# Two-layer transformer with gated linear attention, forgetting attention and feed-forward blocks

A Trainium2 kernel in Tile, and a series of changes to it. Each change is traced through the code, then its result is given.

Each of two layers runs a gated linear attention and a forgetting attention over T = 1040 positions, then an output product and a feed-forward block. Products run on the tensor engine with operands split into high and low `F32R` parts, while Vector and Scalar evacuate PSUM and apply norms, gates and softmax. In `fox` a Python loop walks four head pairs in 18 steps each, with key-bias tiles `cb` that receive the diagonal mask one block at a time, and `Work` generators fill the gaps with the next products. Large tiles come from `Slots`, results pass between phases through DRAM tiles such as `mixd`, and some work is put on the list `self.later` to be issued further on. The scheduler derives the waits for data from the accesses in program order and frees a slot only after every accessor of its tile.

## The inputs

The reference program's inputs, by name, type and shape:

~~~text
x: float32 [1, 1024, 1024]
meta_tokens: float32 [16, 1024]
attn_norm: float32 [2, 1024]
w_in: float32 [2, 1024, 3096]
w_alpha_up: float32 [2, 16, 256]
b_alpha: float32 [2, 256]
b_forget: float32 [2, 8]
gla_norm: float32 [2, 512]
fox_norm: float32 [2, 512]
w_out: float32 [2, 1024, 1024]
ffn_norm: float32 [2, 1024]
w_up: float32 [2, 1024, 5632]
conv_w: float32 [2, 3, 5632]
conv_b: float32 [2, 5632]
w_down: float32 [2, 2816, 1024]
final_norm: float32 [1024]
~~~

## The kernel

This version passes the check below. Parts that the changes do not touch are left out, as marked.

~~~python
from contextlib import ExitStack
import numpy as np
import concourse.bass as bass
import concourse.tile as tile
from concourse import mybir
from concourse._compat import with_exitstack
from concourse.masks import make_identity
F32 = mybir.dt.float32
F32R = mybir.dt.float32r
BF16 = mybir.dt.bfloat16
AF = mybir.ActivationFunctionType
ALU = mybir.AluOpType
AX = mybir.AxisListType
PSUM = bass.MemoryType.PSUM
DRAM = bass.MemoryType.DRAM
D = 1024
SEQ = 1024
DEPTH = 2
META = 16
T = META + SEQ
KD = D // 128
NFF = 22
EPS = 1e-6
BIG = 3.0e38
CH = [(0, 400), (400, 384), (784, 256)]
CH_LAST = [(8, 392), (400, 384), (784, 256)]
CH_OUT = [(16, 512), (528, 256), (784, 256)]
CTILES = [(0, 4), (4, 7), (7, 9)]
FT, NT, FIRST = 116, 9, 112
CH_FOX = [(0, 344), (344, 348), (692, 348)]
SCORES = [(0, 460), (460, 464), (924, 116)]
LOW = 924
P_BUFS = 3
NSLOT = 33
M_GK, M_GQ, M_GV, M_GR, M_REM, M_FQ, M_FK, M_FV, M_WO, M_UP = 0, 2, 4, 8, 12, 13, 17, 21, 25, 33
N_M = M_UP + 2 * NFF
V_AN, V_FN, V_BA, V_CW, V_CB, V_GN, V_XN, V_BF = 0, 8, 16, 18, 150, 194, 198, 202
NV = 203
V_FIN = DEPTH * NV
GROUPS, LAST = (("n", 0, 3), ("s", 3, 8), ("r", 11, 4), ("r", 15, 4)), (19, 3)
HALVES, HALVES_LAST, HALVES_OUT = (0, 520, 520), (8, 524, 516), (16, 528, 512)
AHEAD = 4
FIRST_OPS = {2: 2, 7: 5}
NSPLIT = 4
FEED = 2
N_DMA_SUM = 5
class Slots:
# ... lines 48 to 50 left out
    def add(self, pool, n, prefix):
        ids = [(pool, f"{prefix}{i}") for i in range(n)]
        self.free += ids
        return ids
# ... lines 55 to 57 left out
    def get(self, dtype, name, shape=(128, T), first=()):
        id = next((i for i in self.free if i in first), None) or next(i for i in self.free if i not in self.lent)
        self.free.remove(id)
        pool, tag = id
        t = pool.tile(list(shape), dtype, tag=tag, name=name)
        return Slot(t, id)
    def put(self, *slots):
        for s in slots:
            self.free.append(s.id)
class Slot:
    def __init__(self, t, id):
        self.t, self.id = t, id
    def __getitem__(self, i):
        return self.t[i]
class Rings:
# ... lines 73 to 85 left out
    def tile(self, shape, dtype, tag, name, bufs=None):
        key = tag, self.stream
        i = self.next.get(key, 0)
        self.next[key] = i + 1
        ids = self.tags[self.stream][tag]
        return self.pool.tile(shape, dtype, tag=f"w{ids[i % len(ids)]}", name=name)
class PsumTags:
    def __init__(self, tags):
        self.tags = tags
    def tile(self, shape, dtype, tag, name):
        pool, tag, bufs = self.tags[tag]
        return pool.tile(shape, dtype, tag=tag, name=name, bufs=bufs)
class Work:
    def __init__(self):
        self.q, self.left, self.boxes, self.debt = [], 0.0, [], 0.0
# ... lines 101 to 103 left out
    def add(self, gen, cost):
        self.q.append(gen)
        self.left += cost
    def run(self, us):
        us += self.debt
        while us > 0 and self.q:
            try:
                c = next(self.q[0])
                us -= c
                self.left -= c
            except StopIteration:
                self.q.pop(0)
        self.debt = us if self.q else 0.0
    def drain(self):
        self.run(1e9)
        self.debt = 0.0
def mm_us(n):
    return max(n / 2400.0, 0.107) + 0.0025
class Kern:
    def __init__(self, ctx, tc, hT0, wm, wd, vec, wau, out):
# ... lines 124 to 127 left out
        c = ctx.enter_context(tc.tile_pool(name="consts", bufs=1))
        self.vec = c.tile([128, V_FIN + KD + 1], F32, name="vec")
        nc.scalar.dma_start(self.vec[:, 0:V_FIN + KD], vec)
        self.ident = c.tile([128, 128], F32, name="ident")
        make_identity(nc, self.ident[:])
        self.mask = c.tile([128, 128], F32, name="mask")
# ... lines 134 to 136 left out
        self.ones = c.tile([128, 128], F32, name="ones")
# ... lines 138 to 140 left out
        self.wp = Rings(ctx.enter_context(tc.tile_pool(name="w", bufs=1)))
        self.slots = Slots()
        self.slots.add(ctx.enter_context(tc.tile_pool(name="slots", bufs=1)), NSLOT, "s")
        dp = ctx.enter_context(tc.tile_pool(name="dr", bufs=1, space=DRAM))
        self.hd = [dp.tile([128, T], F32, name=f"hd{k}") for k in range(KD)]
        self.mixd = [dp.tile([128, T], F32, name=f"mixd{k}") for k in range(KD)]
        self.ogd = [dp.tile([128, T], F32, name=f"ogd{k}") for k in range(4)]
        self.hm = [dp.tile([128, T], F32, name=f"hm{k}") for k in range(KD)]
        self.actd = [dp.tile([128, T], F32, name=f"actd{j}") for j in range(NFF)]
        self.cd = dp.tile([8, T], F32, name="cd")
        self.later = []
        self.att = False
    def v(self, lyr, off, i=0, rows=slice(None)):
        o = lyr * NV + off + i
        return self.vec[rows, o:o + 1]
    def weights(self, src, slots=None, keep=None, vec=False):
# ... lines 157 to 159 left out
        if slots:
            HI, LO = slots
        for k0 in range(0, nk, 4):
            n = min(4, nk - k0)
            raw = self.wp.tile([128, 4, 128], F32, tag="raw", name="raw", bufs=4)
# ... lines 165 to 167 left out
            elif keep:
                hi, lo = (keep[0].tile([128, 4, 128], F32R, tag=t, name="keep", bufs=b) for t, b in keep[1])
            else:
                hi = self.wp.tile([128, 4, 128], F32R, tag="hi", name="hi")
                lo = self.wp.tile([128, 4, 128], F32R, tag="lo", name="lo")
# ... lines 173 to 178 left out
    def narrow_weights(self, src):
        nc = self.nc
        parts = []
        for k0 in range(0, src.shape[1], 4):
            raw = self.wp.tile([128, 4, 128], F32, tag="raw", name="raw", bufs=4)
            nc.sync.dma_start(raw[:], src[:, k0:k0 + 4, :])
            both = self.wp.tile([128, 4, 128], F32R, tag="hi", name="both")
# ... lines 186 to 189 left out
        return parts
    def stream(self, tiles):
        ahead = None
        for i, (src, f) in enumerate(tiles):
# ... lines 194 to 206 left out
    def unit(self, pp, box, src, ks, xs, c0, n, evac, feed=()):
# ... lines 208 to 218 left out
        ps = pp.tile([128, 512], F32, tag="mm", name="mm")
# ... lines 220 to 228 left out
    def add_tile(self, work, pp, src, xs, chunks, evac, ks=range(KD), w=None, feed=None, vec=False):
        box = {"src": src, "work": work, "vec": vec}
        if w is not None:
            box["w"] = w
        work.boxes.append(box)
        for j, (c0, n) in enumerate(chunks):
            work.add(self.unit(pp, box, src, ks, xs, c0, n, evac, (feed or {}).get(j, ())), len(ks) * 3 * mm_us(n))
    def dense3(self, pp, w, xs, chunks, evac):
        pss = [pp.tile([128, 512], F32, tag="mm", name="mm") for _ in chunks]
        K = len(w)
# ... lines 239 to 244 left out
    def inv_rms(self, out, total, y0, a, count, pin=False, view=lambda x: x):
# ... lines 246 to 255 left out
        nc.vector.scalar_tensor_tensor(out=out, in0=a, scalar=1.5, in1=y0, op0=ALU.add, op1=ALU.mult)
    def rsqrt(self, out, v, y0, a, scale):
        nc = self.nc
        nc.scalar.activation(y0, v, AF.Ln, scale=scale)
# ... lines 260 to 277 left out
    def norm_square(self, nm, h, c0, n, add=None):
# ... lines 279 to 284 left out
        else:
            sq = nm["tp"].tile([128, nm.get("width", 400)], F32, tag="sq", name="sq", bufs=2)
            nc.scalar.activation(sq[:, :n], h, AF.Square)
            (add or nc.gpsimd).tensor_tensor(out=acc, in0=acc, in1=sq[:, :n], op=ALU.add)
    def norm_scale(self, nm, pp, c0, n, tag="mm"):
        nc = self.nc
        r = nm["r"][:, c0:c0 + n]
        if c0 not in nm["done"]:
            nm["done"].add(c0)
            ps = pp.tile([128, 512], F32, tag=tag, name="ssq")
# ... lines 295 to 297 left out
    def norm_root(self, nm, ps, c0, n):
        tp = nm["tp"]
        w = nm.get("width", 400)
        y0 = tp.tile([128, w], F32, tag="y0", name="y0", bufs=1)
        a = tp.tile([128, w], F32, tag="ra", name="ra", bufs=1)
        self.inv_rms(nm["r"][:, c0:c0 + n], ps[:, :n], y0[:, :n], a[:, :n], D, pin=nm.pop("pin", False))
    def split(self, hi, lo, src, scale=None):
        nc = self.nc
        if scale is None:
            nc.scalar.copy(hi, src)
            nc.vector.tensor_tensor(out=lo, in0=src, in1=hi.bitcast(F32), op=ALU.subtract)
        else:
            nc.scalar.mul(hi, src, scale)
            nc.vector.scalar_tensor_tensor(out=lo, in0=src, scalar=scale, in1=hi.bitcast(F32),
                                           op0=ALU.mult, op1=ALU.subtract)
    def stack(self, out, x, again, low):
        nc = self.nc
        hi = out[0:32]
        nc.scalar.copy(hi, x)
        nc.vector.tensor_tensor(out=out[low:low + 32], in0=x, in1=hi.bitcast(F32), op=ALU.subtract)
        nc.scalar.copy(out[again:again + 32], x)
    def log_sigmoid(self, dst, tmp, x, b, one):
        nc = self.nc
        nc.scalar.activation(tmp, x, AF.Abs, bias=b)
        nc.scalar.activation(tmp, tmp, AF.Exp, scale=-1.0)
        nc.scalar.activation(tmp, tmp, AF.Ln, bias=one)
        nc.vector.tensor_scalar(out=dst, in0=x, scalar1=b, scalar2=0.0, op0=ALU.add, op1=ALU.min)
        nc.vector.tensor_tensor(out=dst, in0=dst, in1=tmp, op=ALU.subtract)
    def head(self, tiles, pp, nm, feed):
# ... lines 327 to 333 left out
        for j, (c0, n) in enumerate(CH):
            for t, (src, evac) in enumerate(tiles):
# ... lines 336 to 349 left out
                ps = pp.tile([128, 512], F32, tag=tags[i % 5], name="mm")
# ... lines 351 to 363 left out
                if t == 2:
                    self.flush()
                waiting.append((evac, ps, c0, n))
                if t == (1 if j == 1 else 2):
                    self.norm_scale(nm, pp, c0, n, "tr")
# ... lines 369 to 373 left out
    def gla_products(self, lyr, p, gp, pp, nm, g):
        nc = self.nc
        s = self.slots
        rs = lambda c0, n: self.norm_scale(nm, pp, c0, n)
        g["gk"] = gk = s.get(F32, "gk")
        g["gq"] = gq = s.get(F32, "gq")
        g["gv"] = [s.get(F32, "gv", (128, 8, 128)) for _ in range(2)]
        g["gvm"] = gvm = gp.tile([META, 2, 128], F32, tag="gvm", name="gvm", bufs=2)
        def ev_k(ps, c0, n):
            nc.vector.tensor_tensor(out=gk[:, c0:c0 + n], in0=ps, in1=rs(c0, n), op=ALU.mult)
            if c0 + n == T:
                self.later.append(lambda: self.gla_decay(lyr, p, gp, pp, g))
        def ev_q(ps, c0, n):
            nc.vector.scalar_tensor_tensor(out=gq[:, c0:c0 + n], in0=ps, scalar=0.125, in1=rs(c0, n),
                                           op0=ALU.mult, op1=ALU.mult)
        def ev_v(hh):
            def ev(ps, c0, n):
                vt = gp.tile([128, 400], F32, tag="vt", name="vt", bufs=3)
                nc.vector.tensor_tensor(out=vt[:, :n], in0=ps, in1=rs(c0, n), op=ALU.mult)
                self.later.append(lambda: self.to_natural(pp, vt, c0, n, self.gv_store(g["gv"][hh], gvm, hh)))
            return ev
        W = lambda m: self.wm[lyr, m]
        return [(W(M_GK + p), ev_k), (W(M_GV + 2 * p), ev_v(0)), (W(M_GV + 2 * p + 1), ev_v(1)), (W(M_GQ + p), ev_q)]
    def gv_store(self, gv, gvm, hh):
        nc = self.nc
        def st(t0, nt, src, meta):
            if meta:
                nc.vector.tensor_copy(gvm[:, hh, :], src)
# ... lines 402 to 404 left out
    def to_natural(self, pp, src, c0, n, store):
        nc = self.nc
        t0, t1 = CTILES[[c for c, _ in CH].index(c0)]
        tr = pp.tile([128, 4, 128], F32, tag="tr", name="tr")
# ... lines 409 to 417 left out
    def gla_decay(self, lyr, p, gp, pp, g):
        nc = self.nc
        rem, gk = g["rem"], g["gk"]
        A = gp.tile([128, T], F32, tag="A", name="A")
        B = gp.tile([128, T], F32, tag="B", name="B")
        for c0, n in CH:
            z = pp.tile([128, 512], F32, tag="S", name="z")
# ... lines 425 to 436 left out
        g["dec"] = dec = gp.tile([128, 16], F32, tag="dec", name="dec", bufs=2)
# ... lines 438 to 440 left out
    def gla_steps(self, lyr, p, gp, pp, g, fill):
        nc = self.nc
        gk, gq, gv, gvm, dec = g["gk"], g["gq"], g["gv"], g["gvm"], g["dec"]
        S = None
        tail = []
        for (c0, n), (t0, t1) in zip([(0, META), (META, 384)] + CH[1:], [(0, 1), (1, 4)] + CTILES[1:]):
            nt = t1 - t0
            rows = META if t0 == 0 else 128
            kd = gp.tile([128, 3, 128], F32, tag="kd", name="kd", bufs=2)
            tr = pp.tile([128, 4, 128], F32, tag="tr", name="tr")
# ... lines 451 to 456 left out
            o = [pp.tile([128, 4, 128], F32, tag=("av", "tr")[hh], name="o") for hh in range(2)]
            us = []
            ub = {}
            for j, r0, r1, c in chunks:
                if r0 not in ub:
                    ub[r0] = pp.tile([128, 4, 128], F32, tag="S", name="u")
# ... lines 463 to 470 left out
            for u, (j, r0, r1, c) in zip(us, chunks):
                Sn = gp.tile([128, 128], F32, tag="St", name="St", bufs=8)
# ... lines 473 to 477 left out
                S = Sn
# ... lines 479 to 486 left out
            for hh in range(2):
                ps = o[hh][:rows, :nt, :]
                sq = gp.tile([128, 3, 128], F32, tag="osq", name="osq")
                nc.scalar.activation(sq[:rows, :nt, :], ps, AF.Square)
                vv = gp.tile([128, 3], F32, tag="ovv", name="ovv", bufs=2)
                nc.vector.tensor_reduce(out=vv[:rows, :nt], in_=sq[:rows, :nt, :], axis=AX.X, op=ALU.add)
                y0 = gp.tile([128, 3], F32, tag="oy", name="oy", bufs=2)[:rows, :nt]
                a = gp.tile([128, 3], F32, tag="oa", name="oa", bufs=2)[:rows, :nt]
                self.inv_rms(y0, vv[:rows, :nt], y0, a, 128)
                on = gp.tile([128, 3, 128], F32, tag="on", name="on", bufs=2)
# ... lines 497 to 500 left out
            for hh in range(2):
                tr = pp.tile([128, 4, 128], F32, tag="tr", name="tr")
                for j in range(nt):
                    nc.tensor.transpose(tr[:, j, :rows], ons[hh][:rows, j, :], self.ident[:rows, :rows])
                og = gp.tile([128, 384], F32, tag="og", name="og", bufs=2)
# ... lines 506 to 510 left out
    def fox_products(self, lyr, p, work, sp, pp, nm, q):
# ... lines 512 to 519 left out
        q["Vm"] = Vm = self.vmp.tile([FT, 2, 2, 64], F32R, tag="Vm", name="Vm", bufs=2)
        lo, hi = slice(0, 64), slice(64, 128)
        def ev_q(ps, c0, n):
            cs = slice(c0, c0 + n)
            t = sp.tile([128, 400 if self.vt_bufs == 3 else 348], F32, tag="vt", name="qt", bufs=self.vt_bufs)[:, :n]
# ... lines 525 to 530 left out
        def ev_k(ps, c0, n):
            cs = slice(c0, c0 + n)
            t = sp.tile([128, 400 if self.vt_bufs == 3 else 348], F32, tag="vt", name="kt", bufs=self.vt_bufs)[:, :n]
# ... lines 534 to 540 left out
        def natural(vt, c0, n):
            t0 = 3 * [c for c, _ in CH_FOX].index(c0)
            tr = pp.tile([128, 4, 128], F32, tag="tr", name="tr")
# ... lines 544 to 547 left out
            for e in range(2):
                d = slice(64 * e, 64 * e + 64)
                self.split(V[e][:FT, t0:t0 + nt, 0, :], V[e][:FT, t0:t0 + nt, 1, :], tr[:FT, :nt, d])
                if nt < 3:
                    self.split(Vm[:, e, 0, :], Vm[:, e, 1, :], tr[:FT, 2, d])
        def ev_v(ps, c0, n):
            vt = sp.tile([128, 400 if self.vt_bufs == 3 else 348], F32, tag="vt", name="vt", bufs=self.vt_bufs)
            nc.vector.tensor_tensor(out=vt[:, :n], in0=ps, in1=rs(c0, n), op=ALU.mult)
            self.later.append(lambda: natural(vt, c0, n))
        for m, ev in ((M_FQ + p, ev_q), (M_FK + p, ev_k), (M_FV + p, ev_v)):
            self.add_tile(work, pp, self.wm[lyr, m], xs, CH_FOX, ev)
    def fox_free(self, q):
        self.slots.put(*q["qA"], *q["kA"], *q["kL"], *q["V"])
    def gr_products(self, lyr, h, work, ap, pp, nm, dst=None):
        nc = self.nc
        def ev(ps, c0, n):
            og = ap.tile([128, 348], F32, tag="gog", name="gog", bufs=2)
            nc.sync.dma_start(og[:, :n], self.ogd[h][:, c0:c0 + n])
            e = ap.tile([128, 348], F32, tag="ge", name="ge", bufs=1)
            x = ap.tile([128, 348], F32, tag="vt", name="gx", bufs=self.vt_bufs)[:, :n]
            nc.vector.tensor_tensor(out=x, in0=ps, in1=nm["r"][:, c0:c0 + n], op=ALU.mult)
            e, og = e[:, :n], og[:, :n]
            y = ap.tile([128, 348], F32, tag="gy", name="gy", bufs=1)[:, :n]
            nc.vector.tensor_scalar(out=e, in0=x, scalar1=-87.0, scalar2=None, op0=ALU.max)
            nc.scalar.activation(e, e, AF.Exp, scale=-1.0)
            nc.scalar.activation(y, e, AF.Ln, bias=self.ones[:, 0:1])
            nc.scalar.activation(y, y, AF.Exp, scale=-1.0)
            nc.vector.tensor_tensor(out=og, in0=x, in1=og, op=ALU.mult)
            def refine():
                nc.vector.scalar_tensor_tensor(out=e, in0=e, scalar=1.0, in1=y, op0=ALU.add, op1=ALU.mult)
                nc.vector.scalar_tensor_tensor(out=y, in0=e, scalar=-2.0, in1=y, op0=ALU.add, op1=ALU.mult)
                to = x if dst is None else dst[:, c0:c0 + n]
                nc.vector.scalar_tensor_tensor(out=to, in0=y, scalar=-1.0, in1=og, op0=ALU.mult, op1=ALU.mult)
                if dst is None:
                    nc.gpsimd.dma_start(self.mixd[h][:, c0:c0 + n], x)
            def behind():
                with self.tc.issue_after(self.scored.ins):
                    refine()
            self.later.append(behind)
        self.add_tile(work, pp, self.wm[lyr, M_GR + h], nm["x"], CH_FOX if dst is None else CH_FOX[::-1], ev)
    @staticmethod
    def rows_of(i):
        return FT if i else FIRST
    @staticmethod
    def start_of(i):
        return FIRST + FT * (i - 1) if i else 0
    def fox_scores(self, e, i, q, cb, den, ap, pp):
        nc = self.nc
        rows = self.rows_of(i)
        kend = self.start_of(i) + rows
        qs = slice(kend - rows, kend)
        m = ap.tile([128, 3], F32, tag="m", name="m", bufs=4)
        Ps = []
        for c0, n in SCORES:
            if c0 >= kend:
                break
            k1 = min(c0 + n, kend)
            n = k1 - c0
            S = pp.tile([128, 512], F32, tag="S", name="S")
            nc.tensor.matmul(S[:rows, :n], q["qA"][e][:, qs], q["kA"][e][:, c0:k1], start=True, stop=False)
            nc.tensor.matmul(S[:rows, :n], q["qA"][e][:, qs], q["kL"][e][:, c0:k1], start=False, stop=True)
            ci = len(Ps)
            if ci == 0:
                P = ap.tile([128, LOW], F32, tag="P", name="P", bufs=P_BUFS)
            elif ci == 2:
                P = ap.tile([FT, FT], F32, tag="Ps", name="Ps", bufs=2)
            x = P[:rows, c0:k1] if ci < 2 else P[:rows, :n]
            self.scored = nc.vector.tensor_tensor_reduce(out=x, in0=S[:rows, :n], in1=cb[:rows, c0:k1],
                                                         scale=1.0, scalar=(BIG if ci == 0 else m[:rows, ci - 1:ci]),
                                                         op0=ALU.add, op1=ALU.min, accum_out=m[:rows, ci:ci + 1])
            Ps.append(P)
        nch = len(Ps)
        low = m[:rows, nch - 1:nch]
        d2 = ap.tile([128, 2], F32, tag="d2", name="d2", bufs=2) if nch == 3 else None
        x = Ps[0][:rows, :min(kend, LOW)]
        nc.scalar.activation(x, x, AF.Exp, scale=-1.0, bias=low, accum_out=(den if nch < 3 else d2[:rows, 0:1]))
        if nch == 3:
            x = Ps[2][:rows, :rows]
            nc.scalar.activation(x, x, AF.Exp, scale=-1.0, bias=low, accum_out=d2[:rows, 1:2])
            nc.vector.tensor_tensor(out=den, in0=d2[:rows, 0:1], in1=d2[:rows, 1:2], op=ALU.add)
        return Ps
    def fox_transposes(self, i, ci, P, PT, qoff, pp):
        nc = self.nc
        rows = self.rows_of(i)
        id_ = self.ident[:rows, :rows]
        tr = pp.tile([128, 4, 128], F32, tag="S" if ci == 2 else "tr", name="tr")
        qs = slice(qoff, qoff + rows)
        if ci == 2:
            nc.tensor.transpose(tr[:FT, 0, :FT], P[:FT, :FT], id_)
            self.split(PT[2][:, 0, :], PT[2][:, 1, :], tr[:FT, 0, :FT])
            return
        nt = min(4 * ci + 4, i + 1) - 4 * ci
        for j in range(nt):
            t = 4 * ci + j
            o, w = self.start_of(t), FT if i else FIRST
            nc.tensor.transpose(tr[:w, j, :rows], P[:rows, o:o + w], id_)
        self.split(PT[ci][:w, :nt, 0, qs], PT[ci][:w, :nt, 1, qs], tr[:w, :nt, :rows])
    def fox_av(self, e, tiles, q, PT, avs, pp, part):
        nc = self.nc
        if part == 0:
            PT["av"] = pp.tile([128, 256], F32, tag="av", name="av")
# ... lines 649 to 663 left out
    def fox_fold(self, tiles, avs, den, ap, pp):
# ... lines 665 to 667 left out
        fo = pp.tile([128, 2, 2, 2, 64], F32, tag="S", name="fo")
# ... lines 669 to 673 left out
        f = ap.tile([128, 2, 2, 64], F32, tag="ff", name="ff", bufs=1)
# ... lines 675 to 678 left out
        vv, d2, y0, a = (ap.tile([128, 2, 2], F32, tag=f"f{x}", name=f"f{x}", bufs=1)[:rows, :nt] for x in "vdya")
# ... lines 680 to 689 left out
    def fox_store(self, lyr, p, tiles, on, ap, pp, mix):
        nc = self.nc
        n = FT * (len(tiles) - 1) + self.rows_of(tiles[-1])
        tr = pp.tile([128, 4, 128], F32, tag="S", name="tr")
        trf = tr[:].rearrange("p a b -> p (a b)")
        for ti in range(len(tiles)):
            w = self.rows_of(tiles[ti])
            nc.tensor.transpose(trf[:, FT * ti:FT * ti + w],
                                on[:w, ti].rearrange("p a b -> p (a b)"), self.ident[:w, :w])
        c0 = self.start_of(tiles[0])
        if mix is not None:
            self.split(mix[0][:, c0:c0 + n], mix[1][:, c0:c0 + n], trf[:, :n], self.v(lyr, V_XN, p))
            return
        st = ap.tile([128, 2 * FT], F32, tag="fst", name="fst", bufs=1)
        nc.scalar.mul(st[:, :n], trf[:, :n], self.v(lyr, V_XN, p))
        nc.gpsimd.dma_start(self.mixd[4 + p][:, c0:c0 + n], st[:, :n])
    def fox(self, lyr, ap, pp, qs, plan, mix3):
        nc = self.nc
        groups = ((7, 8), (5, 6), (3, 4), (1, 2), (0,))
        steps = [(p, g, e, ti) for p in range(4) for g in range(5) for e in range(2)
                 for ti in reversed(range(len(groups[g])))]
        first = [steps.index((p, 0, 0, 1)) for p in range(4)]
        starts = [f + 4 for f in first] + [first[3] + 8, len(steps) + 8]
        cbs, state, due = {}, {}, {}
        work, p_next = plan(-1), 0
        def at(slot, kind, f):
            due.setdefault((slot, kind), []).append(f)
        def run(slot, kind):
            for f in due.pop((slot, kind), ()):
                f()
        for n in range(len(steps) + 8):
            if p_next < 5 and n == starts[p_next]:
                work.drain()
                if 0 < p_next < 4:
                    self.fox_free(qs[p_next - 1])
                work = plan(p_next)
                p_next += 1
# ... lines 727 to 729 left out
            if n < len(steps):
                p, g, e, ti = steps[n]
                tiles = groups[g]
                i = tiles[ti]
                rows = self.rows_of(i)
                if g == 0 and e == 0 and ti == 1:
                    if p:
                        self.slots.put(*cbs[p - 1])
                    cbs[p] = [self.slots.get(F32, "cb") for _ in range(2)]
                    for x in range(2):
                        nc.sync.dma_start(cbs[p][x][:, :T],
                                          self.cd[2 * p + x:2 * p + x + 1, :].to_broadcast([128, T]))
                        self.fox_mask(cbs[p][x], NT - 1)
                if e == 0 and ti == len(tiles) - 1:
                    state[p, g] = {"den": ap.tile([128, 2, 2], F32, tag="den", name="den", bufs=3)}
                st = state[p, g]
                if ti == len(tiles) - 1:
                    st[e] = {}
                with self.tc.high_priority(8):
                    Ps = self.fox_scores(e, i, qs[p], cbs[p][e], st["den"][:rows, ti, e:e + 1], ap, pp)
                if i:
                    self.fox_mask(cbs[p][e], i - 1)
                self.fox_schedule(lyr, at, n, p, e, ti, i, tiles, Ps, st, qs[p], ap, pp, mix3)
            parts = [c for c in "12" if (n, "av" + c) in due or (n, "T" + c) in due]
            work.run(fill_us / (1 + len(parts)))
# ... lines 755 to 761 left out
        self.slots.put(*cbs[3])
        self.fox_free(qs[3])
    def fox_mask(self, cb, i):
        rows, q0 = self.rows_of(i), self.start_of(i)
        x = cb[:rows, q0:q0 + rows]
        self.nc.gpsimd.tensor_tensor(out=x, in0=x, in1=self.mask[:rows, :rows], op=ALU.add)
    def fox_schedule(self, lyr, at, n, p, e, ti, i, tiles, Ps, st, q, ap, pp, mix3):
        PT = st[e]
        def T_(ci, P):
            def f():
                if ti == len(tiles) - 1 and ci == 0:
                    for key in range(2):
                        PT[key] = ap.tile([FT, 4, 2, 2 * FT], F32R, tag=f"PT{key}", name=f"PT{key}", bufs=1)
                    if i == NT - 1:
                        PT[2] = ap.tile([FT, 2, FT], F32R, tag="PT2", name="PT2", bufs=1)
                self.fox_transposes(i, ci, P, PT, FT * ti, pp)
            return f
        for ci, P in enumerate(Ps):
            at(n + 2, f"T{ci}", T_(ci, P))
        if ti == len(tiles) - 1:
            PT["nch"] = len(Ps)
        if ti:
            return
        def av(ci):
            def f():
                if e == 0 and ci == 0:
                    one = len(tiles) == 1
                    st["avs"] = ap.tile([128, 2, FT if one else 2 * FT], F32, tag="av1" if one else "avs",
                                        name="avs", bufs=1)
                self.fox_av(e, tiles, q, PT, st["avs"], pp, ci)
            return f
        def fold():
            st["on"] = self.fox_fold(tiles, st["avs"], st["den"], ap, pp)
        def store():
            self.fox_store(lyr, p, tiles, st["on"], ap, pp, mix3() if p == 3 else None)
        for ci in range(PT["nch"]):
            at(n + 3, f"av{ci}", av(ci))
        if e == 1:
            at(n + 4, "fold", fold)
            at(n + 6, "store", store)
    def attention(self, lyr, nm, hsrc, chunks, feed):
        tc, nc, s = self.tc, self.nc, self.slots
        with tc.tile_pool(name=f"aps{lyr}", bufs=2, space=PSUM, reuse_waits="tile") as pp2, \
                tc.tile_pool(name=f"aps1{lyr}", bufs=1, space=PSUM, reuse_waits="tile") as pp1, \
                tc.tile_pool(name=f"vm{lyr}", bufs=2, reuse_waits="tile") as self.vmp:
# ... lines 807 to 809 left out
            with tc.tile_pool(name=f"gla{lyr}", bufs=1, reuse_waits="tile") as gp:
                nm["tp"] = gp
                fd = feed(self.wm[lyr, M_REM])
                self.reset = gp.tile([128, T], BF16, name="reset")
                nc.gpsimd.memset(self.reset[:], 1.0)
                nc.gpsimd.memset(self.reset[:, 0:1], 0.0)
                nc.gpsimd.memset(self.reset[:, META:T].rearrange("p (c t) -> p c t", t=64)[:, :, 0:1], 0.0)
                wau = gp.tile([32, 256], F32, name="wraw")
                nc.gpsimd.memset(wau[:], 0.0)
                nc.gpsimd.dma_start(wau[0:16], self.wau_d[:, lyr, :])
                self.wau = gp.tile([96, 256], F32R, name="wau")
                self.stack(self.wau, wau[:], 64, 32)
                rem = gp.tile([96, T], F32R, tag="rem", name="rem")
                lc = gp.tile([128, T], F32, tag="A", name="lc")
                ls = gp.tile([128, T], F32, tag="B", name="ls")
                lr = slice(32, 40)
                def ev_rem(ps, c0, n):
                    r = self.norm_scale(nm, pp, c0, n)
                    t = gp.tile([40, 400], F32, tag="rt", name="rt", bufs=2)[:, :n]
                    nc.scalar.copy(t, ps[64:104])
                    nc.vector.tensor_tensor(out=t, in0=ps[0:40], in1=t, op=ALU.add)
                    nc.vector.tensor_tensor(out=t, in0=t, in1=r[0:40], op=ALU.mult)
                    self.stack(rem[:, c0:c0 + n], t[0:32], 32, 64)
                    self.log_sigmoid(ls[lr, c0:c0 + n], lc[lr, c0:c0 + n], t[lr],
                                     self.v(lyr, V_BF, 0, lr), self.ones[lr, 0:1])
                    if c0 + n == T:
                        nc.vector.tensor_tensor_scan(out=lc[lr, :], data0=self.ones[lr, 0:1].to_broadcast([8, T]),
                                                     data1=ls[lr, :], initial=0.0, op0=ALU.mult, op1=ALU.add)
                        nc.gpsimd.dma_start(self.cd[:], lc[lr, :])
                work = Work()
                add = lambda tiles: [self.add_tile(work, pp, src, nm["x"], CH, ev) for src, ev in tiles]
                g = [{"rem": rem}, {"rem": rem}]
                tiles = [(self.wm[lyr, M_REM], ev_rem)] + self.gla_products(lyr, 0, gp, pp, nm, g[0])
                self.head(tiles[:3], pp, nm, fd)
                self.wp.stream = True
# ... lines 845 to 852 left out
                self.flush()
                self.fox_products(lyr, 0, work, gp, pp, nm, qs[0])
                self.gla_steps(lyr, 1, gp, pp, g[1], lambda us: work.run(us * 1.3))
                work.drain()
                self.flush()
            self.att, self.vt_bufs = True, 2
            with tc.tile_pool(name=f"att{lyr}", bufs=2, reuse_waits="tile") as ap, \
                    tc.tile_pool(name=f"lent{lyr}", bufs=1, reuse_waits="tile") as lp:
                s.lent = s.add(lp, 2, f"a{lyr}_")
                box = {}
                KORD = (4, 5, 0, 1, 2, 3, 6)
                def plan(p):
# ... lines 865 to 867 left out
                    if p < 3:
                        self.fox_products(lyr, p + 1, w, ap, pp, nm, qs[p + 1])
                        self.gr_products(lyr, p, w, ap, pp, nm)
                    elif p == 3:
                        land = box["land"] = [s.get(F32, f"h{k}") for k in range(KD - 1)]
                        for k in (4, 5, 0, 1):
                            nc.gpsimd.dma_start(land[k][:, :T], self.mixd[k][:])
                        self.later.append(lambda: nc.gpsimd.dma_start(land[2][:, :T], self.mixd[2][:]))
                        self.gr_products(lyr, 3, w, ap, pp, nm, land[3])
                    elif p == 4:
                        land = box["land"]
                        for c0, n in reversed(CH):
                            nc.gpsimd.dma_start(land[6][:, c0:c0 + n], self.mixd[6][:, c0:c0 + n])
                        for x in nm["x"]:
                            s.put(*x)
                        s.put(nm["r"])
                        mix = box["mix"] = [(s.get(F32R, f"mh{k}"), s.get(F32R, f"ml{k}")) for k in range(KD)]
                        hT = box["hT"] = land + [s.get(F32, "h7")]
                        ready = self.weights(self.wm[lyr, M_WO], vec=True)
                        def split(j):
                            c0, n = CH[j]
                            def one(k):
                                self.split(mix[k][0][:, c0:c0 + n], mix[k][1][:, c0:c0 + n], land[k][:, c0:c0 + n])
                            def residual():
                                for m in range(NSPLIT):
                                    nc.gpsimd.dma_start(hT[m][:, c0:c0 + n], hsrc[m][:, c0:c0 + n])
                            return [lambda k=k: one(k) for k in KORD] + [residual]
                        for m in range(NSPLIT):
# ... lines 896 to 908 left out
    def up_operand(self, lyr, j, p, fw, raws, odd):
        if j == 2 and p in (1, 2):
            src = fw.tile([128, 4, 128], F32, tag="raw2", name="raw2")
# ... lines 912 to 914 left out
    def block_operand(self, u, g, nk, j, p, fw, raws, odd, by_dma=False):
        nc = self.nc
        if j not in raws:
            q = raws[j] = {}
            for name, src, k0, own in (("A11", u, 0, True), ("A21", g, 0, False), ("A22", g, nk, False), ("A12", u, nk, True)):
                q[name] = self.wp.tile([128, 4, 128], F32, tag="raw", name="raw", bufs=4) if own else \
                    fw.tile([128, 4, 128], F32, tag="raw2", name="raw2")
                nc.sync.dma_start(q[name][:, :nk, :], src[:, k0:k0 + nk, :])
            if by_dma:
                q["S1"] = fw.tile([128, 4, 128], F32, tag="raw2", name="raw2")
# ... lines 925 to 927 left out
        def combine(out, a, b, op):
            if out not in q:
                q[out] = fw.tile([128, 4, 128], F32, tag="raw2", name="raw2")
# ... lines 931 to 941 left out
    def up_split(self, src, fw, odd, nk=4):
        nc = self.nc
        pool, x = (fw, "2") if odd else (self.wp, "")
        hi = pool.tile([128, 4, 128], F32R, tag="hi" + x, name="hi", bufs=3)
        lo = pool.tile([128, 4, 128], F32R, tag="lo" + x, name="lo", bufs=3)
# ... lines 947 to 949 left out
    def ffn_up(self, lyr, mix, hT, pp, fw, halves, o0, during_last):
        nc, s = self.nc, self.slots
        W = halves[2]
# ... lines 953 to 955 left out
        bank2 = lambda name, i: pp.tile([128, 2, 512], F32, tag=f"p{i}", name=name, bufs=1)
# ... lines 957 to 960 left out
        X = {}
        def operand(x):
            X[x] = [[s.get(F32R, f"x{x}", (128, 2, 520)) for _ in range(2)] for _ in range(2)]
        def put(x, k, src, lo=None):
            hi_, lo_ = (X[x][i][k // 2].t[:, k % 2, :W] for i in range(2))
            nc.scalar.copy(hi_, src)
            (lo or nc.vector).tensor_tensor(out=lo_, in0=src, in1=hi_.bitcast(F32), op=ALU.subtract)
# ... lines 968 to 986 left out
        diff = lambda k: half(dd[k // 2], k % 2)
        def scale(h):
            ps, r = bank2("ssq", 3), acc[:, sl[h]]
            for c in range(2):
# ... lines 991 to 1168 left out
    def prepare(self, halves, acts, X):
        nc, s = self.nc, self.slots
        W = halves[2]
# ... lines 1172 to 1215 left out
                def put(p, src):
                    hi = get(f"x{p}", F32R)
                    lo = get(f"x{p}", F32R) if m == 2 else hi
                    h, l = (hi[:, :m, :W], lo[:, :m, :W]) if m == 2 else (hi[:, 0:1, :W], hi[:, 1:2, :W])
                    self.split(h, l, src[:, :m, :W])
                    X[g0][p].append(([hi, lo] if m == 2 else [hi], h, l))
# ... lines 1222 to 1257 left out
    def down_blocks(self, lyr, g0, ng, X, pp, fw, halves, after):
# ... lines 1259 to 1263 left out
        NP = KD // 2
# ... lines 1265 to 1297 left out
        def run():
            for i, (j, p) in enumerate(seq):
                ensure(i + AHEAD)
                q = st.setdefault(j, {})
                bank, begins = {2: "y", 5: "x", 3: "x"}.get(p, "a"), p in (1, 2, 5)
                if begins:
                    place = {1: j % 2, 2: 3, 5: 2}[p]
                    q[bank] = pp.tile([128, 2, 512], F32, tag=f"p{place}", name="down", bufs=1)
                ps, w = q[bank], ops[i]
                ops[i] = None
                for k in range(nk):
                    _, hi, lo = X[p][k // 2]
                    for c in range(2):
                        self.mm3(ps[:, c, :n], w[k], (hi[:, k % 2, :], lo[:, k % 2, :]), c * n, n,
                                 begins and k == 0, k == nk - 1, not begins)
                evacuate(j, p)
                if j == NP - 1:
                    for held, _, _ in X.pop(p):
                        s.put(*held)
                    if len(ops) == len(seq):
                        after()
                    self.pump(1, 3)
                elif j and p == 5:
                    self.pump(1, 4)
        return ensure, run
    def ffn_down(self, lyr, pp, fw, halves, acts, X, ids):
# ... lines 1324 to 1337 left out
        def plain(kind, g0, ng, m, w, nxt):
# ... lines 1339 to 1345 left out
            for h in range(2):
                ps = pp.tile([128, 2, 512], F32, tag=f"p{(2 * m + h) % 4}", name="down", bufs=1)
# ... lines 1348 to 1376 left out
        def run():
            blocks = None
            for i, part in enumerate(parts):
                nxt = parts[i + 1] if i + 1 < len(parts) else None
                if not isinstance(part, list):
                    complete(lambda: built(part))
                    blocks[1]()
                    continue
                if nxt:
                    then = parts[i + 2] if i + 2 < len(parts) else []
                    blocks = self.down_blocks(lyr, *nxt, X[nxt[0]], pp, fw, halves,
                                              lambda t=then: len(ahead) < 2 and fetch(t))
                for k, t in enumerate(part):
                    for _ in range(2):
                        if len(ahead) < k + 3:
                            fetch(part)
                    if nxt and k >= len(part) - 2:
                        blocks[0](2 * (k - len(part) + 2) + 1)
                    plain(*t, ahead[k], nxt)
                ahead.clear()
            if not hT:
                load_residual()
            complete(lambda: all(j in acts for j in range(LAST[0], sum(LAST))))
            return hT
# ... lines 1401 to 1405 left out
    def down_last(self, lyr, hT, pp, dchunks, acts, at_end, es):
# ... lines 1407 to 1418 left out
        for c0, n in dchunks:
            if final and c0 + n == T:
                break
            for m in range(KD):
                ps = pp.tile([128, 512], F32, tag="mm", name="mm")
# ... lines 1424 to 1441 left out
    def last_chunk(self, nm, hT, w, a, pp, c0, n, before, scalings):
        nc = self.nc
        h0, late = hT[0][:, c0:c0 + n], []
        banks = [pp.tile([128, 512], F32, tag="mm", name="mm")[:, :n] for _ in range(KD)]
        for m in range(1, KD):
            nc.scalar.copy(banks[m], hT[m][:, c0:c0 + n])
        for m in range(KD):
# ... lines 1449 to 1455 left out
            else:
                late.append(nm["tp"].tile([128, 256], F32, tag="sql", name="sql", bufs=4)[:, :n])
# ... lines 1458 to 1462 left out
            if m == 2:
                ssq = pp.tile([128, 512], F32, tag="mm", name="ssq")
# ... lines 1465 to 1487 left out
    def run(self):
        tc, nc, s = self.tc, self.nc, self.slots
        nm = self.norm_begin(None, lambda k: self.v(0, V_AN, k))
        def feed(src):
            land = [s.get(F32, "hin") for _ in range(KD)]
            part = lambda j, k: (land[k][:, CH[j][0]:sum(CH[j])], *CH[j])
            def load(j):
                c0, n = CH[j]
                for k in range(KD):
                    nc.sync.dma_start(land[k][:, c0:c0 + n], self.hT0[k, :, c0:c0 + n])
            w = self.narrow_weights(src)
            return {"w": w, "load": load,
                    "split": lambda j: [self.norm_split(nm, k, *part(j, k)) for k in range(KD)],
                    "square": lambda j: [self.norm_square(nm, *part(j, k)) for k in range(KD)],
                    "end": lambda: s.put(*land)}
        hsrc = [self.hT0[k] for k in range(KD)]
        for lyr in range(DEPTH):
            last = lyr == DEPTH - 1
            chunks = CH_LAST if last else CH
            mix, hT = self.attention(lyr, nm, hsrc, chunks, feed)
            o0 = CH_OUT[0][0] if last else 0
            dch = CH_OUT if last else CH
            acts, X = {}, {g0: {p: [] for p in range(1, 8)} for kind, g0, _ in GROUPS if kind == "s"}
            halves = HALVES_OUT if last else HALVES
            self.prep = self.prepare(halves, acts, X)
            self.need = next(self.prep)
            with tc.tile_pool(name=f"ffn{lyr}", bufs=1, reuse_waits="tile") as fp, \
                    tc.manual_schedule(engines={mybir.EngineType.PE}):
                ids = s.add(fp, 6, f"e{lyr}_")
                with tc.tile_pool(name=f"ups{lyr}", bufs=1, space=PSUM, reuse_waits="tile") as pp, \
                        tc.tile_pool(name=f"up{lyr}", bufs=7, reuse_waits="tile") as fw:
                    tail, down = self.ffn_down(lyr, pp, fw, halves, acts, X, ids)
                    self.ffn_up(lyr, mix, hT, pp, fw, HALVES_LAST if last else HALVES, o0, tail)
                    hT = down()
                with tc.tile_pool(name=f"dps{lyr}", bufs=8, space=PSUM, reuse_waits="tile") as pp, \
                        tc.tile_pool(name=f"down{lyr}", bufs=1, reuse_waits="tile") as dp:
                    ids += s.add(dp, 3 if last else 4, f"d{lyr}_")
                    def at_end():
                        s.drop([i for i in s.free if i in ids])
                        if not last:
                            n = self.norm_begin(dp, lambda k: self.v(lyr + 1, V_AN, k))
                        else:
                            n = {"r": s.get(F32, "r"), "gain": None, "tp": dp, "width": 512, "done": set(), "fed": set()}
                        n["pin"] = True
                        return n
                    nm = self.down_last(lyr, hT, pp, dch, acts, at_end, ids)
                    s.put(*hT)
                    s.drop([i for i in s.free if i in ids])
            hsrc = self.hd
            feed = lambda src: None
@with_exitstack
def kernel_body(ctx: ExitStack, tc: tile.TileContext, hT0, wm, wd, vec, wau, out):
    Kern(ctx, tc, hT0, wm, wd, vec, wau, out).run()
# ... lines 1541 to 1562 left out
_OUTS = [((KD, 128, SEQ), 'float32')]
def kernel(**inputs):
# ... lines 1565 to 1569 left out
    for name, a in layout(**{k: np.asarray(v) for k, v in inputs.items()}).items():
        a = np.ascontiguousarray(a)
        arrays[f"in_{name}_dram"] = a
        args.append(nc.dram_tensor(f"in_{name}_dram", a.shape, mybir.dt.from_np(a.dtype), kind="ExternalInput").ap())
    for i, (shape, dtype) in enumerate(_OUTS):
        dt = mybir.dt.from_np(np.dtype(dtype))
        args.append(nc.dram_tensor(f"out_{i}_dram", shape, dt, kind="ExternalOutput").ap())
# ... lines 1577 to 1582 left out
~~~

## The check

Each version is built for the chip and then run in the instruction-level simulator with its race detector on. The run must end, and the outputs must be finite and agree with the reference within bounds. A version can fail by a data race (a PSUM bank conflict among them), a semaphore race, a deadlock, NaN or inf, wrong values, a read of memory that it has not written, or a refusal by the build. The simulator fills memory that was never written with NaN and refuses most reads of bytes that still belong to an earlier tile. Tile gives a tile its slot at its first write; tiles of one tag take their slots in the order in which the code first writes them, while other ready work may be reordered; a deadlock over slots is found when the kernel is built.

## Change 1, to the kernel above

~~~diff
--- before.py
+++ after.py
@@ -39,6 +39,7 @@
 V_FIN = DEPTH * NV
 GROUPS, LAST = (("n", 0, 3), ("s", 3, 8), ("r", 11, 4), ("r", 15, 4)), (19, 3)
 HALVES, HALVES_LAST, HALVES_OUT = (0, 520, 520), (8, 524, 516), (16, 528, 512)
+NFEW, FEW_AT = FIRST + 2 * FT, FIRST + 4 * FT
 AHEAD = 4
 FIRST_OPS = {2: 2, 7: 5}
 NSPLIT = 4
@@ -573,17 +574,12 @@
             nc.scalar.activation(y, e, AF.Ln, bias=self.ones[:, 0:1])
             nc.scalar.activation(y, y, AF.Exp, scale=-1.0)
             nc.vector.tensor_tensor(out=og, in0=x, in1=og, op=ALU.mult)
-            def refine():
-                nc.vector.scalar_tensor_tensor(out=e, in0=e, scalar=1.0, in1=y, op0=ALU.add, op1=ALU.mult)
-                nc.vector.scalar_tensor_tensor(out=y, in0=e, scalar=-2.0, in1=y, op0=ALU.add, op1=ALU.mult)
-                to = x if dst is None else dst[:, c0:c0 + n]
-                nc.vector.scalar_tensor_tensor(out=to, in0=y, scalar=-1.0, in1=og, op0=ALU.mult, op1=ALU.mult)
-                if dst is None:
-                    nc.gpsimd.dma_start(self.mixd[h][:, c0:c0 + n], x)
-            def behind():
-                with self.tc.issue_after(self.scored.ins):
-                    refine()
-            self.later.append(behind)
+            nc.vector.scalar_tensor_tensor(out=e, in0=e, scalar=1.0, in1=y, op0=ALU.add, op1=ALU.mult)
+            nc.vector.scalar_tensor_tensor(out=y, in0=e, scalar=-2.0, in1=y, op0=ALU.add, op1=ALU.mult)
+            to = e if dst is None else dst[:, c0:c0 + n]
+            nc.vector.scalar_tensor_tensor(out=to, in0=y, scalar=-1.0, in1=og, op0=ALU.mult, op1=ALU.mult)
+            if dst is None:
+                nc.gpsimd.dma_start(self.mixd[h][:, c0:c0 + n], e)
         self.add_tile(work, pp, self.wm[lyr, M_GR + h], nm["x"], CH_FOX if dst is None else CH_FOX[::-1], ev)
     @staticmethod
     def rows_of(i):
@@ -612,9 +608,9 @@
             elif ci == 2:
                 P = ap.tile([FT, FT], F32, tag="Ps", name="Ps", bufs=2)
             x = P[:rows, c0:k1] if ci < 2 else P[:rows, :n]
-            self.scored = nc.vector.tensor_tensor_reduce(out=x, in0=S[:rows, :n], in1=cb[:rows, c0:k1],
-                                                         scale=1.0, scalar=(BIG if ci == 0 else m[:rows, ci - 1:ci]),
-                                                         op0=ALU.add, op1=ALU.min, accum_out=m[:rows, ci:ci + 1])
+            nc.vector.tensor_tensor_reduce(out=x, in0=S[:rows, :n], in1=cb[:rows, c0:k1],
+                                           scale=1.0, scalar=(BIG if ci == 0 else m[:rows, ci - 1:ci]),
+                                           op0=ALU.add, op1=ALU.min, accum_out=m[:rows, ci:ci + 1])
             Ps.append(P)
         nch = len(Ps)
         low = m[:rows, nch - 1:nch]
@@ -717,6 +713,12 @@
         def run(slot, kind):
             for f in due.pop((slot, kind), ()):
                 f()
+        def load_bias(p, e):
+            cb = cbs[p, e] = self.slots.get(F32, "cb")
+            nc.sync.dma_start(cb[:, :T], self.cd[2 * p + e:2 * p + e + 1, :].to_broadcast([128, T]))
+            self.fox_mask(cb, NT - 1)
+        def bias(i):
+            return few if e == 0 and i < 3 else cbs[p, e]
         for n in range(len(steps) + 8):
             if p_next < 5 and n == starts[p_next]:
                 work.drain()
@@ -732,23 +734,28 @@
                 tiles = groups[g]
                 i = tiles[ti]
                 rows = self.rows_of(i)
+                if n == 0:
+                    load_bias(0, 0)
                 if g == 0 and e == 0 and ti == 1:
                     if p:
-                        self.slots.put(*cbs[p - 1])
-                    cbs[p] = [self.slots.get(F32, "cb") for _ in range(2)]
-                    for x in range(2):
-                        nc.sync.dma_start(cbs[p][x][:, :T],
-                                          self.cd[2 * p + x:2 * p + x + 1, :].to_broadcast([128, T]))
-                        self.fox_mask(cbs[p][x], NT - 1)
+                        self.slots.put(cbs[p - 1, 1])
+                    load_bias(p, 1)
+                if (g, e, ti) == (1, 1, 0):
+                    few = cbs[p, 1][:, FEW_AT:FEW_AT + NFEW]
+                    nc.sync.dma_start(few, self.cd[2 * p:2 * p + 1, 0:NFEW].to_broadcast([128, NFEW]))
+                if (g, e, ti) == (3, 0, 1):
+                    self.slots.put(cbs[p, 0])
+                    if p < 3:
+                        load_bias(p + 1, 0)
                 if e == 0 and ti == len(tiles) - 1:
                     state[p, g] = {"den": ap.tile([128, 2, 2], F32, tag="den", name="den", bufs=3)}
                 st = state[p, g]
                 if ti == len(tiles) - 1:
                     st[e] = {}
                 with self.tc.high_priority(8):
-                    Ps = self.fox_scores(e, i, qs[p], cbs[p][e], st["den"][:rows, ti, e:e + 1], ap, pp)
+                    Ps = self.fox_scores(e, i, qs[p], bias(i), st["den"][:rows, ti, e:e + 1], ap, pp)
                 if i:
-                    self.fox_mask(cbs[p][e], i - 1)
+                    self.fox_mask(bias(i - 1), i - 1)
                 self.fox_schedule(lyr, at, n, p, e, ti, i, tiles, Ps, st, qs[p], ap, pp, mix3)
             parts = [c for c in "12" if (n, "av" + c) in due or (n, "T" + c) in due]
             work.run(fill_us / (1 + len(parts)))
@@ -759,7 +766,7 @@
                 run(n, "T" + c)
                 work.run(fill_us / (1 + len(parts)))
         work.drain()
-        self.slots.put(*cbs[3])
+        self.slots.put(cbs[3, 1])
         self.fox_free(qs[3])
     def fox_mask(self, cb, i):
         rows, q0 = self.rows_of(i), self.start_of(i)
@@ -870,9 +877,8 @@
                         self.gr_products(lyr, p, w, ap, pp, nm)
                     elif p == 3:
                         land = box["land"] = [s.get(F32, f"h{k}") for k in range(KD - 1)]
-                        for k in (4, 5, 0, 1):
+                        for k in (4, 5, 0, 1, 2):
                             nc.gpsimd.dma_start(land[k][:, :T], self.mixd[k][:])
-                        self.later.append(lambda: nc.gpsimd.dma_start(land[2][:, :T], self.mixd[2][:]))
                         self.gr_products(lyr, 3, w, ap, pp, nm, land[3])
                     elif p == 4:
                         land = box["land"]
~~~

The change computes the gate of `gr_products` without deferral, loads `land[2]` at once, and gives each head's bias its own load and release, with a short copy `few` kept inside `cbs[p, 1]`. Two things are to be checked: whether no score with `e == 1` still needs the columns from `FEW_AT` when `few` is loaded, and whether `cbs[p, 0]` has had its last use when it is put back.

`groups[1]` is `(5, 6)`, so the step `(g, e, ti) == (1, 1, 0)` is tile 5 of the second head. `FEW_AT` is 112 + 4·116 = 576 and `NFEW` is 344, so the DMA overwrites columns 576 to 919 of `cbs[p, 1]` with row 2p of `self.cd`. The same step then calls `fox_scores` with `bias(i)`, which returns `cbs[p, 1]` because e is 1. There `kend` is 576 + 116 = 692, and the second chunk of `SCORES` reads `cb[:rows, c0:k1]` from 460 to 692. The score waits for the DMA, so columns 576 to 691 carry the other head's bias for keys 0 to 115. The mask that `fox_mask` added there after tile 6 is lost too.

`cbs[p, 0]` is read last by the score of tile 3. The mask after it and the scores of tiles 2, 1 and 0 with e == 0 use `few`, and the slot goes back at `(3, 0, 1)`, which is tile 2. That place holds, but queries 576 to 691 of the second head in every pair come out wrong.

Verdict: it gives wrong values.

Result: the version gave wrong values.

~~~text
output 0 (1, 1024, 1024): relative error 2.992e-01 (under 2e-2 is asked for); farthest at (0, 639, 502): -2.7577991485595703 for 9.215768814086914
~~~

## Change 2, to the kernel above

~~~diff
--- before.py
+++ after.py
@@ -573,17 +573,12 @@
             nc.scalar.activation(y, e, AF.Ln, bias=self.ones[:, 0:1])
             nc.scalar.activation(y, y, AF.Exp, scale=-1.0)
             nc.vector.tensor_tensor(out=og, in0=x, in1=og, op=ALU.mult)
-            def refine():
-                nc.vector.scalar_tensor_tensor(out=e, in0=e, scalar=1.0, in1=y, op0=ALU.add, op1=ALU.mult)
-                nc.vector.scalar_tensor_tensor(out=y, in0=e, scalar=-2.0, in1=y, op0=ALU.add, op1=ALU.mult)
-                to = x if dst is None else dst[:, c0:c0 + n]
-                nc.vector.scalar_tensor_tensor(out=to, in0=y, scalar=-1.0, in1=og, op0=ALU.mult, op1=ALU.mult)
-                if dst is None:
-                    nc.gpsimd.dma_start(self.mixd[h][:, c0:c0 + n], x)
-            def behind():
-                with self.tc.issue_after(self.scored.ins):
-                    refine()
-            self.later.append(behind)
+            nc.vector.scalar_tensor_tensor(out=e, in0=e, scalar=1.0, in1=y, op0=ALU.add, op1=ALU.mult)
+            nc.vector.scalar_tensor_tensor(out=y, in0=e, scalar=-2.0, in1=y, op0=ALU.add, op1=ALU.mult)
+            to = e if dst is None else dst[:, c0:c0 + n]
+            nc.vector.scalar_tensor_tensor(out=to, in0=y, scalar=-1.0, in1=og, op0=ALU.mult, op1=ALU.mult)
+            if dst is None:
+                nc.gpsimd.dma_start(self.mixd[h][:, c0:c0 + n], e)
         self.add_tile(work, pp, self.wm[lyr, M_GR + h], nm["x"], CH_FOX if dst is None else CH_FOX[::-1], ev)
     @staticmethod
     def rows_of(i):
@@ -612,9 +607,9 @@
             elif ci == 2:
                 P = ap.tile([FT, FT], F32, tag="Ps", name="Ps", bufs=2)
             x = P[:rows, c0:k1] if ci < 2 else P[:rows, :n]
-            self.scored = nc.vector.tensor_tensor_reduce(out=x, in0=S[:rows, :n], in1=cb[:rows, c0:k1],
-                                                         scale=1.0, scalar=(BIG if ci == 0 else m[:rows, ci - 1:ci]),
-                                                         op0=ALU.add, op1=ALU.min, accum_out=m[:rows, ci:ci + 1])
+            nc.vector.tensor_tensor_reduce(out=x, in0=S[:rows, :n], in1=cb[:rows, c0:k1],
+                                           scale=1.0, scalar=(BIG if ci == 0 else m[:rows, ci - 1:ci]),
+                                           op0=ALU.add, op1=ALU.min, accum_out=m[:rows, ci:ci + 1])
             Ps.append(P)
         nch = len(Ps)
         low = m[:rows, nch - 1:nch]
@@ -870,9 +865,8 @@
                         self.gr_products(lyr, p, w, ap, pp, nm)
                     elif p == 3:
                         land = box["land"] = [s.get(F32, f"h{k}") for k in range(KD - 1)]
-                        for k in (4, 5, 0, 1):
+                        for k in (4, 5, 0, 1, 2):
                             nc.gpsimd.dma_start(land[k][:, :T], self.mixd[k][:])
-                        self.later.append(lambda: nc.gpsimd.dma_start(land[2][:, :T], self.mixd[2][:]))
                         self.gr_products(lyr, 3, w, ap, pp, nm, land[3])
                     elif p == 4:
                         land = box["land"]
~~~

The change runs the last gate operations of `gr_products` at once instead of through `self.later`, stores the result from `e` instead of `x`, and loads `land[2]` directly in `plan(3)`. Two things are to be checked: whether the single-buffered `e` stays intact until its DMA to `mixd[h]` has read it, and whether every write of `mixd[2]` precedes the load of `land[2]` in program order.

`e` has the tag `"ge"` with `bufs=1`. Where `dst` is None, the third `scalar_tensor_tensor` overwrites it from `y` and `og` alone; its old value was consumed by the operation before. `nc.gpsimd.dma_start(self.mixd[h][:, c0:c0 + n], e)` is its last accessor. A slot is released only after all accessors of its tile, and the next `e` takes it at its first write, the `tensor_scalar` with -87.0. That write therefore waits for the full completion of the DMA, and `e` stays intact.

Each pair has 18 steps, so `starts` begins 4, 22, 40, 58. `plan(2)` at n = 40 adds three units for `CH_FOX` through `gr_products`. At n = 58 `work.drain()` calls `run(1e9)`, which steps those generators to their ends before `plan(3)` is called. The stores now stand in `ev` itself, so columns 0 to 343, 344 to 691 and 692 to 1039 of `mixd[2]` are all stored in program order before `land[2]` is loaded. The dependency on the DRAM tile makes the load wait for each store's semaphore, which the Trainium skill's page "DMA: Bandwidth & Descriptors" names as the ordering between two DMAs.

Verdict: it passes the check.

Result: the version passed the check.

## Change 3, on top of change 2

~~~diff
--- before.py
+++ after.py
@@ -573,12 +573,14 @@
             nc.scalar.activation(y, e, AF.Ln, bias=self.ones[:, 0:1])
             nc.scalar.activation(y, y, AF.Exp, scale=-1.0)
             nc.vector.tensor_tensor(out=og, in0=x, in1=og, op=ALU.mult)
-            nc.vector.scalar_tensor_tensor(out=e, in0=e, scalar=1.0, in1=y, op0=ALU.add, op1=ALU.mult)
-            nc.vector.scalar_tensor_tensor(out=y, in0=e, scalar=-2.0, in1=y, op0=ALU.add, op1=ALU.mult)
-            to = e if dst is None else dst[:, c0:c0 + n]
-            nc.vector.scalar_tensor_tensor(out=to, in0=y, scalar=-1.0, in1=og, op0=ALU.mult, op1=ALU.mult)
-            if dst is None:
-                nc.gpsimd.dma_start(self.mixd[h][:, c0:c0 + n], e)
+            def refine():
+                nc.vector.scalar_tensor_tensor(out=e, in0=e, scalar=1.0, in1=y, op0=ALU.add, op1=ALU.mult)
+                nc.vector.scalar_tensor_tensor(out=y, in0=e, scalar=-2.0, in1=y, op0=ALU.add, op1=ALU.mult)
+                to = x if dst is None else dst[:, c0:c0 + n]
+                nc.vector.scalar_tensor_tensor(out=to, in0=y, scalar=-1.0, in1=og, op0=ALU.mult, op1=ALU.mult)
+                if dst is None:
+                    nc.gpsimd.dma_start(self.mixd[h][:, c0:c0 + n], x)
+            self.later.append(refine)
         self.add_tile(work, pp, self.wm[lyr, M_GR + h], nm["x"], CH_FOX if dst is None else CH_FOX[::-1], ev)
     @staticmethod
     def rows_of(i):
~~~

The change moves the last three gate operations and the store to `mixd[h]` into `refine`, which is queued on `self.later`, and puts the result in `x` again. Two things are to be checked: whether every `refine` that stores to `mixd[2]` has run before `plan(3)` loads `land[2]`, and whether `e`, `y`, `og` and `x` keep their values until their `refine` runs.

`ev` now ends with `self.later.append(refine)`, so the store to `mixd[2]` is traced only when that list is worked. `Work.drain` calls `run(1e9)`, which steps the generators in `self.q` and itself works nothing off `self.later`; in `attention` a separate `self.flush()` stands after `work.drain()`. In `fox` at n = 58 the statements after `work.drain()` are `self.fox_free(qs[p_next - 1])` and `work = plan(p_next)`. The last unit of `gr_products` for h = 2 covers (692, 348), and its `refine` is still on the list when `plan(3)` traces the load with k = 2.

Dependencies follow program order, so the load does not wait for that later store; the store waits for the load. In layer 0 nothing has yet written columns 692 to 1039 of `mixd[2]`, and the load reads NaN there.

`e`, `y`, `og` and, where `dst` is None, `x` are all accessed by `refine` and keep their slots until it is done. That place holds, but the load reads 348 unwritten columns.

Verdict: it produces NaN or inf.

Result: the version produced NaN or inf.

~~~text
NonfiniteError: mixd2_92 has 44544 nan elements, 33.46153846153846%
~~~

## Change 4, to the kernel above

~~~diff
--- before.py
+++ after.py
@@ -580,10 +580,7 @@
                 nc.vector.scalar_tensor_tensor(out=to, in0=y, scalar=-1.0, in1=og, op0=ALU.mult, op1=ALU.mult)
                 if dst is None:
                     nc.gpsimd.dma_start(self.mixd[h][:, c0:c0 + n], x)
-            def behind():
-                with self.tc.issue_after(self.scored.ins):
-                    refine()
-            self.later.append(behind)
+            self.later.append(refine)
         self.add_tile(work, pp, self.wm[lyr, M_GR + h], nm["x"], CH_FOX if dst is None else CH_FOX[::-1], ev)
     @staticmethod
     def rows_of(i):
@@ -612,9 +609,9 @@
             elif ci == 2:
                 P = ap.tile([FT, FT], F32, tag="Ps", name="Ps", bufs=2)
             x = P[:rows, c0:k1] if ci < 2 else P[:rows, :n]
-            self.scored = nc.vector.tensor_tensor_reduce(out=x, in0=S[:rows, :n], in1=cb[:rows, c0:k1],
-                                                         scale=1.0, scalar=(BIG if ci == 0 else m[:rows, ci - 1:ci]),
-                                                         op0=ALU.add, op1=ALU.min, accum_out=m[:rows, ci:ci + 1])
+            nc.vector.tensor_tensor_reduce(out=x, in0=S[:rows, :n], in1=cb[:rows, c0:k1],
+                                           scale=1.0, scalar=(BIG if ci == 0 else m[:rows, ci - 1:ci]),
+                                           op0=ALU.add, op1=ALU.min, accum_out=m[:rows, ci:ci + 1])
             Ps.append(P)
         nch = len(Ps)
         low = m[:rows, nch - 1:nch]
~~~

The change queues `refine` on `self.later` directly, without the `issue_after` edge behind the latest score instruction, and no longer records `self.scored`. Two things are to be checked: whether data dependencies alone order `refine` correctly against the reuse of the tiles `e`, `y` and `x`, and whether the deferred load of `land[2]` still follows every store to `mixd[2]`.

`e` and `y` have one slot each, under `"ge"` and `"gy"`, and `x` shares `"vt"`, with `self.vt_bufs` equal to 2. The three Vector operations of `refine` and the DMA from `x` are accessors of these tiles, and a slot is released only after all accessors. The next chunk's first write of `e`, the `tensor_scalar` with -87.0, thus cannot take the slot while a `refine` still needs the old tile. `refine` opens no new tile of these tags, so it waits for nothing that the next chunk holds. The removed `issue_after` gave a NoSync edge behind a score; `refine` uses neither the score's output nor its inputs, so no data rested on that edge.

`gr_products` for h = 2 appends one entry per chunk, three in all, while its units run, and `work.drain()` at n = 58 ends those units. Only then does `plan(3)` append the lambda that loads `land[2]`, behind the three. `refine` takes the place of `behind`, which only wrapped it, so no entry moves. The dependency on `mixd[2]` makes the load wait for all three stores.

Verdict: it passes the check.

Result: the version passed the check.

## Change 5, on top of change 2

~~~diff
--- before.py
+++ after.py
@@ -39,6 +39,7 @@
 V_FIN = DEPTH * NV
 GROUPS, LAST = (("n", 0, 3), ("s", 3, 8), ("r", 11, 4), ("r", 15, 4)), (19, 3)
 HALVES, HALVES_LAST, HALVES_OUT = (0, 520, 520), (8, 524, 516), (16, 528, 512)
+NFEW, FEW_AT = FIRST + 2 * FT, FIRST + 5 * FT
 AHEAD = 4
 FIRST_OPS = {2: 2, 7: 5}
 NSPLIT = 4
@@ -712,6 +713,12 @@
         def run(slot, kind):
             for f in due.pop((slot, kind), ()):
                 f()
+        def load_bias(p, e):
+            cb = cbs[p, e] = self.slots.get(F32, "cb")
+            nc.sync.dma_start(cb[:, :T], self.cd[2 * p + e:2 * p + e + 1, :].to_broadcast([128, T]))
+            self.fox_mask(cb, NT - 1)
+        def bias(i):
+            return few if e == 0 and i < 3 else cbs[p, e]
         for n in range(len(steps) + 8):
             if p_next < 5 and n == starts[p_next]:
                 work.drain()
@@ -727,23 +734,28 @@
                 tiles = groups[g]
                 i = tiles[ti]
                 rows = self.rows_of(i)
+                if n == 0:
+                    load_bias(0, 0)
                 if g == 0 and e == 0 and ti == 1:
                     if p:
-                        self.slots.put(*cbs[p - 1])
-                    cbs[p] = [self.slots.get(F32, "cb") for _ in range(2)]
-                    for x in range(2):
-                        nc.sync.dma_start(cbs[p][x][:, :T],
-                                          self.cd[2 * p + x:2 * p + x + 1, :].to_broadcast([128, T]))
-                        self.fox_mask(cbs[p][x], NT - 1)
+                        self.slots.put(cbs[p - 1, 1])
+                    load_bias(p, 1)
+                if (g, e, ti) == (1, 1, 0):
+                    few = cbs[p, 1][:, FEW_AT:FEW_AT + NFEW]
+                    nc.sync.dma_start(few, self.cd[2 * p:2 * p + 1, 0:NFEW].to_broadcast([128, NFEW]))
+                if (g, e, ti) == (3, 0, 1):
+                    self.slots.put(cbs[p, 0])
+                    if p < 3:
+                        load_bias(p + 1, 0)
                 if e == 0 and ti == len(tiles) - 1:
                     state[p, g] = {"den": ap.tile([128, 2, 2], F32, tag="den", name="den", bufs=3)}
                 st = state[p, g]
                 if ti == len(tiles) - 1:
                     st[e] = {}
                 with self.tc.high_priority(8):
-                    Ps = self.fox_scores(e, i, qs[p], cbs[p][e], st["den"][:rows, ti, e:e + 1], ap, pp)
+                    Ps = self.fox_scores(e, i, qs[p], bias(i), st["den"][:rows, ti, e:e + 1], ap, pp)
                 if i:
-                    self.fox_mask(cbs[p][e], i - 1)
+                    self.fox_mask(bias(i - 1), i - 1)
                 self.fox_schedule(lyr, at, n, p, e, ti, i, tiles, Ps, st, qs[p], ap, pp, mix3)
             parts = [c for c in "12" if (n, "av" + c) in due or (n, "T" + c) in due]
             work.run(fill_us / (1 + len(parts)))
@@ -754,7 +766,7 @@
                 run(n, "T" + c)
                 work.run(fill_us / (1 + len(parts)))
         work.drain()
-        self.slots.put(*cbs[3])
+        self.slots.put(cbs[3, 1])
         self.fox_free(qs[3])
     def fox_mask(self, cb, i):
         rows, q0 = self.rows_of(i), self.start_of(i)
~~~

The change loads and releases the two bias tiles of a pair separately, and serves the first head's three lowest tiles from `few`, a copy inside `cbs[p, 1]` from column `FEW_AT`. Two things are to be checked: whether the columns that `few` overwrites are no longer needed by scores with `e == 1`, and whether all uses of `cbs[p, 0]` come before its slot is put back.

`groups[1]` is `(5, 6)`, so `few` is loaded at tile 5 with e == 1. `FEW_AT` is 112 + 5·116 = 692 and `NFEW` is 344, so columns 692 to 1035 of `cbs[p, 1]` are overwritten, inside T = 1040. The score that follows in that step has `kend` 576 + 116 = 692 and reads columns 0 to 691; tiles 4 to 0 read fewer. The block masked after tile 6 is 576 to 691, outside `few`. Tiles 8, 7 and 6 with e == 1 read higher columns, but they are traced earlier, and the DMA waits for those reads.

With e == 0, `bias(i)` returns `cbs[p, 0]` only for i of 3 and above. Its last use is the score of tile 3 at `(2, 0, 0)`; the mask after it is `fox_mask(bias(i - 1), i - 1)` with i - 1 = 2, which goes to `few`. The slot is put back at `(3, 0, 1)`, tile 2, after two steps with e == 1 that use `cbs[p, 1]`. `few` itself is last read at `(4, 0, 0)`, and `cbs[p, 1]` returns only at the next pair's first step or after the loop.

Verdict: it passes the check.

Result: the version passed the check.
